# A change to a kernel

A Trainium2 kernel in Tile. Each change is traced through the code before it is run; then its result is given, and at the end why.

## The inputs

From the reference program:

~~~python
D_MODEL = 1024
BATCH = 1
SEQ = 2048
DEPTH = 1
N_META = 16
D_SSD = D_MODEL
SSD_HEAD_DIM = 64
SSD_HEADS = D_SSD // SSD_HEAD_DIM
SSD_GROUPS = 4
SSD_STATE = 128
SSD_CONV_K = 4
SSD_CHUNK = 128
SSD_CONV_DIM = D_SSD + 2 * SSD_GROUPS * SSD_STATE
GLA_HEADS = 4
GLA_DK = D_MODEL // 2
GLA_DV = D_MODEL
GLA_HEAD_K = GLA_DK // GLA_HEADS
GLA_HEAD_V = GLA_DV // GLA_HEADS
GLA_GATE_RANK = 16
GLA_GATE_TEMP = 16.0
GLA_CHUNK = 64
N_BRANCH = 2
D_BRANCH = D_MODEL
IN_WIDTHS = (
    D_SSD,
    SSD_CONV_DIM,
    SSD_HEADS,
    GLA_DK,
    GLA_DK,
    GLA_DV,
    GLA_DV,
    GLA_GATE_RANK,
    N_BRANCH * D_MODEL,
)
N_IN = sum(IN_WIDTHS)
EPS = 1e-6
kernel_name = "hybrid_ssd_gla_gated_merge"
_drawn_inputs = setup_inputs
def setup_inputs(seed: int = 0) -> dict:
    key = jax.random.key(seed)
    ks = jax.random.split(key, 16)
    f32 = jnp.float32
    nrm = jax.random.normal
    x = nrm(ks[0], (BATCH, SEQ, D_MODEL), f32)
    meta_tokens = nrm(ks[1], (N_META, D_MODEL), f32)
    norm_w = 1.0 + 0.02 * nrm(ks[2], (DEPTH, D_MODEL), f32)
    w_in = nrm(ks[3], (DEPTH, D_MODEL, N_IN), f32) * D_MODEL ** -0.5
    conv_w = nrm(ks[4], (DEPTH, SSD_CONV_K, SSD_CONV_DIM), f32) * SSD_CONV_K ** -0.5
    conv_b = 0.02 * nrm(ks[5], (DEPTH, SSD_CONV_DIM), f32)
    dt_init = jnp.exp(jax.random.uniform(ks[6], (DEPTH, SSD_HEADS), f32,
                                         minval=math.log(1e-3), maxval=math.log(1e-1)))
    dt_bias = dt_init + jnp.log(-jnp.expm1(-dt_init))
    a_log = jnp.log(jax.random.uniform(ks[7], (DEPTH, SSD_HEADS), f32, minval=1.0, maxval=16.0))
    d_skip = 1.0 + 0.1 * nrm(ks[8], (DEPTH, SSD_HEADS), f32)
    ssd_norm_w = 1.0 + 0.02 * nrm(ks[9], (DEPTH, D_SSD), f32)
    gla_gate_w2 = nrm(ks[10], (DEPTH, GLA_GATE_RANK, GLA_DK), f32) * GLA_GATE_RANK ** -0.5
    gla_gate_b = 0.5 * nrm(ks[11], (DEPTH, GLA_DK), f32)
    gla_norm_w = 1.0 + 0.02 * nrm(ks[12], (DEPTH, GLA_HEAD_V), f32)
    w_branch = nrm(ks[13], (DEPTH, N_BRANCH, D_BRANCH, D_MODEL), f32) * D_BRANCH ** -0.5
    w_out = nrm(ks[14], (DEPTH, D_MODEL, D_MODEL), f32) * D_MODEL ** -0.5
    final_norm_w = 1.0 + 0.02 * nrm(ks[15], (D_MODEL,), f32)
    return {"x": x, "meta_tokens": meta_tokens, "norm_w": norm_w, "w_in": w_in,
            "conv_w": conv_w, "conv_b": conv_b, "dt_bias": dt_bias, "a_log": a_log,
            "d_skip": d_skip, "ssd_norm_w": ssd_norm_w, "gla_gate_w2": gla_gate_w2,
            "gla_gate_b": gla_gate_b, "gla_norm_w": gla_norm_w, "w_branch": w_branch,
            "w_out": w_out, "final_norm_w": final_norm_w}
def setup_inputs(seed=0):
    import zlib
    import numpy as np
    out = dict(_drawn_inputs(seed))
    spreads = {}
    factors = {'norm_w': 3.013,
     'conv_b': 19.448,
     'ssd_norm_w': 200.0,
     'gla_norm_w': 106.192,
     'final_norm_w': 23.433,
     'd_skip': 62.073}
    for name, (base, spread) in spreads.items():
        noise = np.random.default_rng([zlib.crc32(name.encode()), seed]).standard_normal(out[name].shape)
        drawn = base * np.exp(spread * noise) if base else spread * noise
        out[name] = __import__('jax').numpy.asarray(drawn.astype(out[name].dtype))
    for name, factor in factors.items():
        out[name] = (out[name] * factor).astype(out[name].dtype)
    return out
~~~

## The kernel

This version passes the check below. Parts that the changes do not touch are left out, as marked.

~~~python
from contextlib import ExitStack, nullcontext
from itertools import chain
import concourse.bass as bass
import concourse.tile as tile
from concourse import mybir
from concourse._compat import with_exitstack
F32 = mybir.dt.float32
F32R = mybir.dt.float32r
BF16 = mybir.dt.bfloat16
U8 = mybir.dt.uint8
AF = mybir.ActivationFunctionType
ALU = mybir.AluOpType
P = 128
D = 1024
KT = 8
META = 16
BLK = 512
NCH = BLK // P
SG = 4
GH = 4
# ... lines 21 to 29 left out
LATE_G = 2
# ... lines 31 to 35 left out
T_GLA = 16
T_GATE = 32
@with_exitstack
def trunk_kernel(ctx: ExitStack, tc: tile.TileContext, xm, xmt, w_feat, w_tok, w_v3, w_zm, w_br, w_o,
# ... lines 40 to 42 left out
    nblk = seq // BLK
    cnt = [0]
    def mk(pool, shape, dt, tag, **kw):
        cnt[0] += 1
        return pool.tile(shape, dt, tag=tag, name=f"{tag}_{cnt[0]}", **kw)
    base = ctx.enter_context(tc.tile_pool(name="base", bufs=1))
    wdram = ctx.enter_context(tc.tile_pool(name="wdram", bufs=1, space=bass.MemoryType.DRAM))
# ... lines 50 to 52 left out
    def left(name):
        return wdram.tile([P, BLK], F32, tag=name, name=name, bufs=1)
    u_left = [[left(f"u_{b}_{kt}") for kt in range(KT)] for b in range(nblk)]
    y_left = [[[left(f"y{n}_{b}_{kt}") for kt in range(KT)] for b in range(nblk)] for n in range(2)]
    HB = BLK // 2
    UNIT = 2 * BLK
    nsb = seq // UNIT
    def make_sums(pool, tag, nb, braw, sums, j, c, store):
        cs = slice(c * HB, (c + 1) * HB)
        pair = [mk(pool, [P, 512], F32, tag, bufs=nb).rearrange("p (i c) -> p i c", i=2) for _ in range(2)]
        for r, (k, t) in zip((t[:, i] for t in pair for i in range(2)), ((0, 1), (0, 0), (1, 1), (1, 0))):
# ... lines 64 to 69 left out
        for dst, src in zip(sums, pair):
            store.dma_start(dst[j][:, :, cs], src)
    def new_sums(name):
        return [[wdram.tile([P, 2, BLK], F32, tag=f"{name}_t{i}_{j}", name=f"{name}_t{i}_{j}", bufs=1)
                 for j in range(4)] for i in range(2)]
    def braw_u(s):
        return lambda k, t: u_left[2 * s + t][k]
    def braw_y(n, s):
        return lambda k, t: y_left[n][2 * s + t][k]
    def braw_o(k, t):
        return w_o[t, :, k * BLK:(k + 1) * BLK]
# ... lines 81 to 96 stand in the diff
    uodd = inputs.enter_context(tc.tile_pool(name="uodd", bufs=KT))
    wpool = inputs.enter_context(tc.tile_pool(name="wpool", bufs=3))
    first = ctx.enter_context(ExitStack())
    def pool1(name, bufs):
        return first.enter_context(tc.tile_pool(name=name, bufs=bufs, side="right"))
    bpool, wk, sm, const = pool1("bpool", 1), pool1("wk", 2), pool1("sm", 4), pool1("const", 1)
    mk(bpool, [P, 8], F32, "pad")
    mk(spool, [P, 16], F32, "pad", bufs=1)
    pj = ctx.enter_context(tc.tile_pool(name="pj", bufs=3, space=bass.MemoryType.PSUM))
    pt = ctx.enter_context(tc.tile_pool(name="pt", bufs=3, space=bass.MemoryType.PSUM))
    pc = ctx.enter_context(tc.tile_pool(name="pc", bufs=2, space=bass.MemoryType.PSUM))
    def act_tile(dt=F32):
        return mk(wk, [P, 64 + BLK], dt, "act", bufs=NACT)
# ... lines 110 to 125 left out
    ones_t = mk(wk, [P, P], F32, "bt")
    nc.vector.memset(ones_t, 1.0)
    nc.scalar.activation(ones_r, ones_t, AF.Copy)
    s_ssd = const.tile([P, SG, 256], F32, name="s_ssd")
    s_gla = const.tile([P, GH, 256], F32, name="s_gla")
    tails = const.tile([P, 16, 3], F32, name="tails")
    nc.vector.memset(tails, 0.0)
    PAIRS = ("z12", "z3v0", "v12")
# ... lines 134 to 138 left out
    def load_w(key, src, off=0):
        if key in ready:
            return ready.pop(key)
        n = src.shape[-1]
        hl = whl_tile(off)[:, :, :n]
        if key in kept:
            nc.sync.dma_start(hl.bitcast(F32), kept[key])
        else:
            save(2)
            raw = raws.pop(key) if key in raws else load_raw(src)
            split_at[:] = [nc.scalar.activation(hl[:, 0], raw, AF.Copy)]
            with tc.issue_after(first_rows[0].ins) if key == "zm_0" else nullcontext():
                nc.gpsimd.tensor_tensor(hl[:, 1], raw, hl[:, 0].bitcast(F32), op=ALU.subtract)
            kept[key] = wdram.tile([P, 2, n], F32, tag="k_" + key, name="k_" + key, bufs=1)
            unsaved.append([(kept[key], hl.bitcast(F32))])
        return hl[:, 0], hl[:, 1]
    def load_half(i, j, q):
        cs = slice(j * 256, (j + 1) * 256)
        hl = whl_tile()
        save(2)
# ... lines 159 to 163 left out
        unsaved.append([])
        for k in range(2):
            key = f"{PAIRS[i]}_{2 * q + k}"
            if key not in kept:
                kept[key] = wdram.tile([P, 2, 512], F32, tag="k_" + key, name="k_" + key, bufs=1)
            unsaved[-1].append((kept[key][:, :, cs], hl[:, :, k * 256:(k + 1) * 256].bitcast(F32)))
# ... lines 170 to 175 left out
    def save(n):
        while len(unsaved) > n:
            for pair in unsaved.pop(0):
                nc.sync.dma_start(*pair)
    def accum(ps, stat, mov, first, last, **kw):
        (sh, sl), (mh, ml) = stat, mov
        nc.tensor.matmul(ps, sh, mh, start=first, stop=False, **kw)
        nc.tensor.matmul(ps, sh, ml, start=False, stop=False, **kw)
        nc.tensor.matmul(ps, sl, mh, start=False, stop=last, **kw)
    def proj_feat(key, src, segs, moving, part=(0, 1), pss=None, off=0):
# ... lines 186 to 194 left out
    def proj_tok(key, src, u, starts, banks, width=256, per=2, sub=None, pieces=2, off=0):
# ... lines 196 to 305 left out
    for _ in fetch_u(0):
# ... lines 307 to 318 left out
    hgw = const.tile([P, 2], F32, name="hgw")
    nc.vector.tensor_scalar(hgw, gla_w, 0.5, None, op0=ALU.mult)
# ... lines 321 to 354 left out
        o.zs, o.feats, o.vt, o.qk, o.gs = {}, {}, {}, {}, {h: [] for h in range(GH)}
# ... lines 356 to 371 left out
        nc.scalar.activation(e, e, AF.Exp, scale=-1.0)
# ... lines 373 to 382 left out
        ps = bank(pt, "pt")
        nc.tensor.matmul(ps[:, :nck * NH], tri, x.rearrange("p c h -> p (c h)"), start=True, stop=True)
        nc.vector.tensor_copy(tkc[:, :nck].rearrange("p c h -> p (c h)"), ps[:, :nck * NH])
        ps = bank(pt, "pt")
# ... lines 387 to 398 left out
        ps = bank(pt, "pt")
# ... lines 400 to 404 left out
    def gates(o):
        m0, tt, chunks, g_all = o.m0, o.tt, o.chunks, o.g_all
        ast = (act_tile(F32R) if m0 else mk(wk, [P, BLK], F32R, "sq", bufs=NSQ))[:48, :tt]
        for a, n in ([(0, META), (m0, BLK)] if m0 else [(0, BLK)]):
            ps = bank(pt, "pt")
            for i, (ca, cn) in enumerate(chunks):
                if a <= ca < a + n:
                    nc.tensor.transpose(ps[:48, ca - a:ca - a + cn], o.alr[:cn, i], ident[:cn, :cn])
            nc.scalar.activation(ast[:, a:a + n], ps[:48, :n], AF.Copy)
            nc.vector.tensor_tensor(ast[:32, a:a + n], ps[:32, :n], ast[:32, a:a + n].bitcast(F32),
                                    op=ALU.subtract)
            nc.scalar.activation(ast[:16, a:a + n], ps[:16, :n], AF.Copy)
        yield
        if not m0:
            yield
        for h2 in range(0, GH, 2):
            gmt = mk(wk, [P, 2, 32 + BLK], F32, "tok4", bufs=NT4)
            for h in (h2, h2 + 1):
                gm = gmt[:, h % 2, :tt]
                gb = gate_b[:, h:h + 1]
                for i, (a, n) in enumerate(o.segs_all):
                    ps = bank(*((pj, "pj") if m0 and i == 0 else (pt, "pt")))
                    nc.tensor.matmul(ps[:, :n], w2[:, h * P:(h + 1) * P], ast[:, a:a + n],
                                     start=True, stop=True)
                    nc.vector.tensor_scalar(gm[:, a:a + n], ps[:, :n], gb, 0.0, op0=ALU.add, op1=ALU.min)
                    evicted[:] = [nc.scalar.activation(g_all[:, h, a:a + n], ps[:, :n], AF.Abs, bias=gb)]
                if m0 and h == 2:
                    yield
            ga = g_all[:, h2:h2 + 2, :tt]
            nc.scalar.activation(ga, ga, AF.Exp, scale=-1.0)
            nc.scalar.activation(ga, ga, AF.Ln, bias=1.0)
            yield
            for h in (h2, h2 + 1):
                def sums(h=h):
                    nc.vector.tensor_tensor(gmt[:, h % 2, :tt], gmt[:, h % 2, :tt], g_all[:, h, :tt], op=ALU.subtract)
                    for a, n in chunks:
                        nc.vector.tensor_tensor_scan(g_all[:, h, a:a + n], ones[:, :n], gmt[:, h % 2, a:a + n], 0.0,
                                                     op0=ALU.mult, op1=ALU.add)
                if m0:
                    put_off.append(sums)
                else:
                    sums()
                yield
            if m0 and not h2:
                yield
# ... lines 450 to 453 left out
        nc.vector.scalar_tensor_tensor(dst, dst, 1.0, ps, op0=ALU.add, op1=ALU.mult)
# ... lines 455 to 475 left out
        for c, ps in enumerate(pss):
# ... lines 477 to 481 left out
    def proj_z3v0(o):
        pss = four_banks(o)
        yield from proj_tok("z3v0", w_tok[1], o.u, o.starts + [0] * o.ci0, list(enumerate(pss)), 512, 1, 256, 4)
        o.zs[3] = z_tile()
        v_tiles(o, 0)
        for c, ps in enumerate(pss[:NCH]):
            gate_z(o.zs[3][:, c], ps[:, :256])
            split(*[t[:, c] for t in o.vt[0]], ps[:, 256:])
        if o.m0:
            nc.vector.tensor_copy(s_gla[:META, 0], pss[NCH][:META, 256:])
        yield
    def proj_v12(o):
        pss = four_banks(o)
        yield from proj_tok("v12", w_tok[2], o.u, o.starts + [0] * o.ci0, list(enumerate(pss)), 512, 1, pieces=4)
        for h in (1, 2):
            v_tiles(o, h)
        if o.b == nblk - 1:
            begin(gla_scan(o, LATE_G))
        for c, ps in enumerate(pss[:NCH]):
            for i in range(2):
                split(*[t[:, c] for t in o.vt[1 + i]], ps[:, i * 256:(i + 1) * 256])
        if o.m0:
            for i in range(2):
                nc.vector.tensor_copy(s_gla[:META, 1 + i], pss[NCH][:META, i * 256:(i + 1) * 256])
        yield
# ... lines 507 to 510 left out
        for r, ps in enumerate(pss):
# ... lines 512 to 541 left out
    def ssd_scan(o, g):
# ... lines 543 to 573 left out
        held, intra, pair = {}, {}, []
# ... lines 575 to 602 left out
        def off(c):
# ... lines 604 to 615 left out
            nc.vector.tensor_tensor(yt[:, c], yo.rearrange("p a c -> p (a c)"), yt[:, c], op=ALU.add)
        def inside():
            for c0 in range(0, NCH, 2):
# ... lines 619 to 625 left out
                nc.vector.tensor_tensor(yt[:, c0:c0 + 2], yt[:, c0:c0 + 2], py, op=ALU.add)
        def gate(cs):
            nc.vector.tensor_tensor(yt[:, cs], yt[:, cs], o.zs[g][:, cs], op=ALU.mult)
        def square(c):
            with behind() if m0 else nullcontext():
                jk = mk(wk, [P, 256], BF16, "junk", bufs=1)
# ... lines 632 to 642 left out
        gate(slice(0, NCH - 1))
# ... lines 644 to 647 left out
        gate(slice(NCH - 1, NCH))
# ... lines 649 to 651 left out
        for c in range(NCH):
            nc.scalar.activation(yt[:, c], yt[:, c], AF.Identity, scale=r[:, c:c + 1])
# ... lines 654 to 656 left out
        for j in range(2):
# ... lines 658 to 660 left out
            yo = mk(wk, [P, BLK], F32, "gg", bufs=4)
            nc.scalar.activation(yo, ps, AF.Identity, scale=hsw[:, 2 * g + j:2 * g + j + 1])
            nc.scalar.dma_start(y_left[0][o.b][2 * g + j], yo)
    def proj_qk(o, h):
        t0 = T_GLA + 4 * h
        qs = act_tile()
        ps, = proj_feat(f"g{t0}", w_feat[t0], o.segs_real, o.mov, off=o.woff)
        evicted[:] = [nc.scalar.activation(qs[:, :BLK], ps, AF.Copy, scale=QSCALE)]
        yield
        kf = act_tile()
        for ps, (a, n) in zip(proj_feat(f"g{t0 + 1}", w_feat[t0 + 1], o.segs_all, o.mov, off=o.woff), o.segs_all):
            evicted[:] = [nc.scalar.activation(kf[:, a:a + n], ps[:, :n], AF.Copy)]
        o.qk[h] = qs, kf
        yield
    def proj_v(o, h):
        v_tiles(o, h)
        pss, places = halves_of(pj, "pj")
        if o.m0:
            pv5 = bank(pt, "pt")
            places.insert(0, (2, pv5[:, :256]))
        key, src = ("v3", w_v3) if h == GH - 1 else (((h + 3) // 2, (h + 3) % 2), None)
        yield from proj_tok(key, src, o.u, [0] * o.ci0 + o.starts, places, off=0 if o.m0 else 48)
        if o.b == nblk - 1:
            begin(gla_scan(o, h, True))
        if o.m0:
            nc.scalar.activation(s_gla[:META, h], pv5[:META, :256], AF.Copy)
        for r, ps in enumerate(pss):
            split(*[t[:, 2 * r:2 * r + 2].rearrange("p c f -> p (c f)") for t in o.vt[h]], ps)
        yield
    def gla_gates(o, h):
        t0 = T_GLA + 4 * h
        gs = o.gs[h]
        for j in range(2):
            args = f"g{t0 + 2 + j}", w_feat[t0 + 2 + j], o.segs_real, o.mov
            if o.b == nblk - 1 and h == GH - 1 and j:
                pss = proj_feat(*args, part=(0,))
                yield
                ps, = proj_feat(*args, part=(1,), pss=pss)
            else:
                ps, = proj_feat(*args, off=o.woff)
            gg = mk(wk, [P, BLK], F32, "gg", bufs=4)
# ... lines 702 to 714 stand in the diff
        k = kf[:, m0:tt]
        grc = gr.rearrange("p (c t) -> p c t", t=P)
        kd = act_tile()
        gl = mk(sm, [P, NCH + 1], F32, "gl")
        with behind() if m0 else nullcontext():
            nc.scalar.activation(gl[:, :NCH], grc[:, :, P - 1], AF.Copy, scale=ITEMP)
            if m0:
                nc.scalar.activation(gl[:, NCH:], gf[:, META - 1:META], AF.Copy, scale=ITEMP)
        if m0:
            nc.scalar.activation(kd[:, :META], gf[:, :META], AF.Exp, scale=-ITEMP, bias=gl[:, NCH:])
        for c in range(NCH):
            cs = slice(m0 + c * P, m0 + (c + 1) * P)
            nc.scalar.activation(kd[:, cs], gf[:, cs], AF.Exp, scale=-ITEMP, bias=gl[:, c:c + 1])
        nc.vector.tensor_tensor(kd[:, :tt], kd[:, :tt], kf[:, :tt], op=ALU.mult)
# ... lines 729 to 731 left out
        nc.scalar.activation(qg, gr, AF.Exp, scale=ITEMP)
        nc.vector.tensor_tensor(qg, qg, q, op=ALU.mult)
        xa = mk(wk, [P, 2, 64], F32, "xa", bufs=1)
        kqs = {}
        def level_in(half):
# ... lines 737 to 742 left out
            ex = mk(wk, [P, BLK], F32, "sq", bufs=NSQ)
            kq = mk(wk, [P, BLK], F32, "kq", bufs=NKQ)
# ... lines 745 to 748 left out
            nc.scalar.activation(ev[:, :, 0], ev[:, :, 0], AF.Exp, scale=-ITEMP)
            nc.scalar.activation(ev[:, :, 1], ev[:, :, 1], AF.Exp, scale=ITEMP)
# ... lines 751 to 756 left out
        held = {}
        def levels_out(*some):
            pl = {}
            for half in some:
# ... lines 761 to 763 left out
                kq = kqs.pop(half)
# ... lines 765 to 771 left out
            for half, p in pl.items():
                if half == 64:
                    xo = held["far"] = mk(wk, [P, 2, 64], F32, "c1", bufs=NC1)
                    nc.scalar.activation(xo, p, AF.Copy)
                elif half == 32:
                    nc.scalar.activation(xa, p, AF.Copy)
                else:
                    mi = msk[:, LEVELS.index(half), :64].unsqueeze(1).to_broadcast([P, 2, 64])
# ... lines 780 to 783 left out
        if m0:
            ps = bank(pt, "pt")
            nc.tensor.transpose(ps[:META, :P], kd[:, :META], ident)
            btm = mk(wk, [P, P], F32, "bt")
            nc.scalar.activation(btm[:META], ps[:META, :P], AF.Copy)
        kdt = []
        def turn_keys():
# ... lines 791 to 793 left out
            kdt.extend(beside_64("kdt") for _ in range(2))
            split(*[t.rearrange("p c t -> p (c t)") for t in kdt], ps)
        if not last:
# ... lines 797 to 805 left out
        nc.scalar.activation(pn, pn, AF.Exp, scale=ITEMP)
# ... lines 807 to 810 left out
        pd = mk(wk, [P, BLK], F32, "sq", bufs=NSQ)
        nc.vector.tensor_tensor(pd, q, k, op=ALU.mult)
        parts = []
        for src, n, tg, nb in ((pn.rearrange("p r b o -> p (r b o)"), 256, "c1", NC1), (pd, BLK, "sq", NSQ)):
            hl = [mk(wk, [P, n], F32R, tg, bufs=nb) for _ in range(2)]
            split(*hl, src)
            parts.append((hl, n))
# ... lines 818 to 827 left out
        if last:
            turn_keys()
        att = mk(wk, [P, NCH, P], F32, "sq", bufs=NSQ)
# ... lines 831 to 835 left out
        for hl, n in parts:
# ... lines 837 to 839 left out
            sums_.append(ps)
        near = sums_[0][:, :256].rearrange("p (r t) -> p r t", t=P)
        for rows, on in quads:
            nc.vector.copy_predicated(xa[rows], msk[rows, len(LEVELS), :64].unsqueeze(1).to_broadcast([64, 2, 64]),
                                      near[rows, :, on])
        for rows, on in quads:
# ... lines 846 to 850 left out
        atp = [beside_64("atp") for _ in range(2)]
        split(*[t[:, 0::2] for t in atp], att[:, 0::2])
        yield
        ps = bank(pt, "pt")
# ... lines 855 to 857 left out
        def advance(c0):
# ... lines 859 to 861 left out
            for i in range(2):
                c = c0 + i
                states.append(mk(wk, [P, 256], F32, "c1", bufs=NC1) if c < NCH - 1 else s_gla[:, h])
                nc.vector.scalar_tensor_tensor(states[c + 1], states[c], egl[:, c:c + 1], inc[:, i],
                                               op0=ALU.mult, op1=ALU.add)
# ... lines 867 to 869 left out
        ot = mk(wk, [P, NCH, 256], F32, "ot", bufs=1)
        ssq = mk(sm, [P, 4], F32, "ssq")
        for c0 in range(0, NCH, 2):
            two = range(c0, c0 + 2)
            po = bank(pc, "pc").rearrange("p (c f) -> p c f", c=2)
            for i, c in enumerate(two):
# ... lines 876 to 880 left out
            for i, c in enumerate(two):
                jk = mk(wk, [P, 256], BF16, "junk", bufs=1)
                nc.scalar.activation(jk, ot[:, c], AF.Square, accum_out=ssq[:, c:c + 1])
            yield
        with tc.issue_after(summed[-1].ins) if o.b == nblk - 1 and h == GH - 1 and summed else nullcontext():
            r = rstd_of(ssq, 4, 1.0 / 256)
        for c in range(NCH):
            scaled[:] = [nc.scalar.activation(ot[:, c], ot[:, c], AF.Identity, scale=r[:, c:c + 1])]
        yield
        if o.b == nblk - 1 and h == GH - 1:
            yield
        for j in range(2):
# ... lines 893 to 902 stand in the diff
    def step():
        running.extend(begun)
        begun.clear()
        for gen in list(running) if len(running) < 2 or not lastly else list(running)[::-1]:
            if next(gen, running) is running:
                running.remove(gen)
        while put_off:
            with tc.issue_after(convd[-1].ins):
                put_off.pop()()
    def beside_unit(key):
        for j in range(4):
# ... lines 914 to 939 stand in the diff
        loaded = []
        for n in range(KT + 1):
            if n < KT:
                raw = mk(wpool, [P, 512], F32, "wr", bufs=NWR)
                nc.sync.dma_start(raw, u_left[0][n])
                loaded.append(raw)
            if n:
                t = u_tile(0)[:, :, :BLK]
                split(t[:, 0], t[:, 1], loaded[n - 1])
                early_b[1 + (n - 1) // 4, (n - 1) % 4] = t
            yield
    ordered = ExitStack()
    ordered.enter_context(tc.manual_schedule(engines={mybir.EngineType.PE, mybir.EngineType.SP}))
    for b in range(nblk):
        o = new_block(b, next_u[b])
# ... lines 955 to 969 stand in the diff
                late_constants()
        save(0)
    inputs.close()
    def pool2(name, bufs, **kw):
        return ctx.enter_context(tc.tile_pool(name=name, bufs=bufs, reuse_waits="tile", **kw))
    bpl = {6: pool2("bops6", 4)}
    rpl = pool2("raws", 1)
    apl = pool2("aops", 6)
    bt_raws = {"early": (rpl, "br0", 2)}
    g_left = [[left(f"g_{b}_{i}") for i in range(16)] for b in range(nblk)]
    p_left = [[left(f"p_{b}_{d}") for d in range(KT)] for b in range(nblk)]
    m_left = [[wdram.tile([P, 4, BLK], F32, tag=f"m_{b}_{j}", name=f"m_{b}_{j}", bufs=1) for j in range(2)]
              for b in range(nblk)]
    class Stage:
        def __init__(self, name, key, npairs, araw, fetch, use):
            self.name, self.npairs, self.araw, self.fetch, self.use = name, npairs, araw, fetch, use
            self.braw, self.sums = sums[key]
            self.b, self.braws, self.a, self.araws, self.ps, self.snap = {}, {}, {}, {}, {}, {}
        def load_b(self, p, j):
# ... lines 989 to 991 left out
            if p in (7, 5, 3, 4) and self is stages[0]:
# ... lines 993 to 995 left out
            pool, tag, nb = bt_raws["early" if "all" not in bt_raws or (4 * PS.index(p) + j) % 3 == 2 else "all"]
# ... lines 997 to 1016 left out
        def sum_a(self, n):
            a11, a21, a22, a12 = self.araws.pop(n)
            s1, s2, s4 = [mk(rpl, [P, 4, P], F32, "as", bufs=NAS) for _ in range(3)]
            nc.gpsimd.tensor_tensor(s1, a21, a22, op=ALU.add)
# ... lines 1021 to 1023 left out
            self.a[n].update({3: s4, 4: a22, 5: s1, 6: s2, 7: a21})
        def sum_first(self, n):
            a11, a21, a22, a12 = self.araws[n]
            s1, s2 = [mk(rpl, [P, 4, P], F32, "as", bufs=NAS) for _ in range(2)]
            nc.gpsimd.tensor_tensor(s1, a21, a22, op=ALU.add)
            summed[:] = [nc.gpsimd.tensor_tensor(s2, s1, a11, op=ALU.subtract)]
            self.a[n].update({4: a22, 5: s1, 6: s2})
# ... lines 1031 to 1034 left out
        def sum_third(self, n, s2):
            a12 = self.araws.pop(n)[3]
# ... lines 1037 to 1039 left out
        def prep_a(self, n, p):
            src = self.a[n][p]
            t = mk(apl, [P, 2, 4, P], F32R, "a")
            with tc.issue_after(scaled[-1].ins) if n < 2 and p == 6 and self is stages[0] else nullcontext():
# ... lines 1044 to 1046 left out
        def product(self, n, p, early=False):
            key, pool, tag = {1: ("a", pj, "pj"), 6: ("a",) * 3, 5: ("a",) * 3, 3: ("a",) * 3, 2: ("c", pc, "pc"),
                              7: ("b", pt, "pt"), 4: ("b",) * 3}[p]
            if p in (1, 2, 7):
                self.ps[n, key] = bank(pool, tag)
            ps = self.ps[n, key]
            a = self.a[n][p]
            if (self, n, p) == order[-1]:
                for c in (slice(0, HB), slice(HB, BLK)):
# ... lines 1056 to 1059 left out
                    self.use(n, *DONE[p], ps, None, c)
# ... lines 1061 to 1069 left out
            if p in DONE:
                key, sn = {2: ("c", 1), 5: ("b", 5), 4: ("b", 6), 3: ("a", None)}[p]
                self.use(n, *DONE[p], self.ps[n, key], self.snap.get((n, sn)))
        def snapshot(self, n, p, early=False):
# ... lines 1074 to 1076 left out
            self.snap[n, p] = sn
    latest, later, order = [], [], []
    DONE = {2: (0, 0), 5: (1, 1), 4: (1, 0), 3: (0, 1)}
    stores = []
    def store(dst, src):
        stores.append((dst, src))
    def io():
        return mk(opl, [P, BLK], F32, "io", bufs=8)
    def total(ps, snap):
        if snap is None:
            return ps
# ... lines 1088 to 1101 stand in the diff
            d, b = 2 * n + i, 2 * s + t
            th = io()
            nc.sync.dma_start(th, g_left[b][nb * 8 + d])
            part = None
            if nb:
                part = io()
                nc.sync.dma_start(part, p_left[b][d])
            got[n, i, t] = th, part
        def use(n, i, t, ps, snap):
            d, b = 2 * n + i, 2 * s + t
            th, part = got.pop((n, i, t))
            x = total(ps, snap)
            nc.vector.scalar_tensor_tensor(th, th, 1.0, x, op0=ALU.add, op1=ALU.mult)
            if nb == 0:
                store(p_left[b][d], th)
            else:
                nc.vector.tensor_tensor(part, part, th, op=ALU.add)
                store(m_left[b][d // 4][:, d % 4], part)
        return Stage(f"br{nb}{s}", ("b", nb, s), 4,
                     lambda n, i, j: w_br[nb * 8 + 2 * n + i, :, j * BLK:(j + 1) * BLK].rearrange(
                         "p (k c) -> p k c", c=P), fetch, use)
    def out_stage():
        fns, res, ssq, at_once, unfinished = [], {}, {}, [], []
        def fetch(n, i, t):
            r0 = (2 * n + i) * P
            r = res[n, i, t] = io()
            nc.sync.dma_start(r, xm[META + r0:META + r0 + P, t * BLK:(t + 1) * BLK])
            if t and len(fns) < 2:
                for hf in range(2):
                    fns.append(mk(opl, [P, BLK], F32, "br", bufs=4))
                    nc.sync.dma_start(fns[hf], fnw[:, hf * BLK:(hf + 1) * BLK].to_broadcast([P, BLK]))
        def use(n, i, t, ps, snap, cols=None):
            r = res[n, i, t]
            if snap is not None and n >= seq // (2 * P) - 2:
                nc.vector.scalar_tensor_tensor(r, snap, 0.5, r, op0=ALU.mult, op1=ALU.add)
            else:
                ps = total(ps, snap)
# ... lines 1139 to 1145 left out
            latest[:] = [nc.vector.scalar_tensor_tensor(r[:, c], ps[:, c], 0.5, r[:, c], op0=ALU.mult, op1=ALU.add)]
            squared = nc.scalar.activation(jk[:, c], r[:, c], AF.Square, accum_out=q[:, k:k + 1])
            row = n, i, t
            if row == at_once[-1] or (first and (n, i) in [w[:2] for w in at_once[1:]]):
# ... lines 1150 to 1153 left out
                if k == 2:
                    with tc.issue_after(squared.ins):
                        finish(*unfinished.pop())
                    last = nc.vector.scalar_tensor_tensor(q[:, 0:1], q[:, 2:3], 1.0 / D, q[:, 0:1],
                                                          op0=ALU.mult, op1=ALU.add)
                    nc.gpsimd.tensor_tensor(q[:, 0:1], q[:, 0:1], mhalf[:, 0:1], op=ALU.pow)
                    with tc.issue_after(last.ins):
                        nc.vector.tensor_tensor(r[:, c], r[:, c], fns[t][:, c], op=ALU.mult)
                    finish(*row)
            elif row in at_once:
                scale(*row)
                if row == at_once[-2]:
                    unfinished.append(row)
                else:
                    finish(*row)
        def mean(q):
            nc.vector.tensor_tensor(q[:, 0:1], q[:, 0:1], q[:, 1:2], op=ALU.add)
            nc.vector.tensor_scalar(q[:, 0:1], q[:, 0:1], 1.0 / D, EPS, op0=ALU.mult, op1=ALU.add)
        def scale(n, i, t):
# ... lines 1173 to 1175 left out
        def finish(n, i, t):
            r0 = (2 * n + i) * P
            q = ssq[n, i][:, 0:1]
            early, late = res[n, i, 1 - t], res[n, i, t]
            if (n, i, t) in at_once[1:]:
                nc.scalar.activation(early, early, AF.Identity, scale=q)
                if (n, i, t) == at_once[-1]:
                    nc.vector.tensor_scalar(late, late, q, None, op0=ALU.mult)
                else:
                    nc.vector.scalar_tensor_tensor(late, late, q, fns[t], op0=ALU.mult, op1=ALU.mult)
            else:
                for o, fn in ((early, fns[1 - t]), (late, fns[t])):
                    nc.vector.scalar_tensor_tensor(o, o, q, fn, op0=ALU.mult, op1=ALU.mult)
            for hf, o in ((1 - t, early), (t, late)):
                store(out[r0:r0 + P, hf * BLK:(hf + 1) * BLK], o)
# ... lines 1191 to 1193 left out
        for i, (n, p) in enumerate(out_order):
            row = n, *DONE.get(p, (0, 0))
            if p in (3, 4) and i + 4 < len(out_order):
                later.append((i + 1, lambda row=row: behind(scale, *row)))
                later.append((i + 3, lambda row=row: behind(finish, *row)))
            elif p in (3, 4):
                at_once.append(row)
        return Stage("out", ("o",), seq // (2 * P),
                     lambda n, i, j: m_left[(2 * n + i) // 4][j][:, :, (2 * n + i) % 4 * P:((2 * n + i) % 4 + 1) * P],
                     fetch, use)
    PS = (1, 2, 6, 7, 5, 3, 4)
    def pairs_of(npairs, last=False):
        return [(n + i, p) for n in range(0, npairs, 2)
                for p in (PS[:5] + (4, 3) if last and n == npairs - 2 else PS) for i in range(2)]
    out_order = pairs_of(seq // (2 * P), True)
    stages = []
    for s in range(nsb):
        stages += [gate_stage(s), branch_stage(s, 0), branch_stage(s, 1)]
    stages.append(out_stage())
    begins = []
    for st in stages:
        begins.append(len(order))
        order += [(st, *np) for np in (out_order if st is stages[-1] else pairs_of(st.npairs))]
# ... lines 1217 to 1219 left out
    def at(pos, fn):
        pos = max(pos, -1)
        todo.setdefault(int(pos // 1), []).append((pos, fn))
    for i, (st, n, p) in enumerate(order):
        if p == 1 and i >= NEARLY:
            pos = i - LOAD + (n % 2)
            at(pos, lambda st=st, n=n: st.load_a(n))
            at(pos + (3 if i < 28 else 0), lambda st=st, n=n: st.sum_a(n))
    for si, st in enumerate(stages):
        for q in range(0 if si else 12, 28):
            p, j = PS[q // 4], q % 4
            pos = begins[si] - 12 + 0.8 * q if si else {3: -0.5, 4: 5.5, 5: 6.5, 6: 8.5}[q // 4]
            at(pos - (4 if si else 0.1 if q < 16 else 3), lambda st=st, p=p, j=j: st.load_b(p, j))
            at(pos, lambda st=st, p=p, j=j: st.prep_b(p, j))
    for i, (st, n, p) in enumerate(order):
        if i >= NEARLY:
            at(i - AHEAD if i >= AHEAD + NEARLY else -0.95 + 0.1 * i, lambda st=st, n=n, p=p: st.prep_a(n, p))
        if p in DONE:
# ... lines 1238 to 1245 stand in the diff
                    def gen():
                        yield from make_sums(opl, "io", 8, *sums[key], j, c, nc.scalar)
                    g = gen()
                    for k in range(3):
                        at(pos + 2 * k, lambda: next(g, None))
                begin_sums()
    def run(i):
        for _, fn in sorted(todo.get(i, []), key=lambda e: e[0]):
            fn()
    def flush(due):
        for dst, src in due:
            nc.scalar.dma_start(dst, src)
    st = stages[0]
    st.b.update(early_b)
    second = {}
    def first_sums(n):
        st.sum_first(n)
        second[n] = st.a[n][6]
    for n in range(2):
        at(-0.5, lambda n=n: st.sum_second(n))
        at(0, lambda n=n: st.sum_third(n, second[n]))
    def b_ops(j):
        st.load_b(6, j)
        st.prep_b(6, j)
    def early(n, p):
        st.product(n, p, True)
        flush(stores)
        stores.clear()
    between = {
        0: [lambda: st.load_a(0), lambda: st.load_a(1), lambda: st.load_b(6, 0), lambda: st.load_b(6, 1)],
        1: [],
        2: [lambda: st.prep_a(0, 1), lambda: st.prep_a(1, 1), lambda: first_sums(0), lambda: first_sums(1)],
        3: [lambda: early(0, 1), lambda: st.prep_a(0, 2)],
        4: [lambda: early(1, 1), lambda: st.prep_a(1, 2)],
        5: [lambda: early(0, 2), lambda: st.prep_b(6, 0), lambda: st.load_b(6, 2)],
        6: [lambda: early(1, 2), lambda: st.prep_b(6, 1), lambda: st.load_b(6, 3)],
        7: [lambda: st.prep_a(0, 6), lambda: st.prep_b(6, 2)],
        8: [lambda: st.prep_b(6, 3), lambda: early(0, 6), lambda: st.prep_a(1, 6)],
# ... lines 1284 to 1296 left out
    bpl.update({p: pool2(f"bops{p}", 4, side="right") for p in (7, 5, 3, 4)})
    opl, spl = pool2("outs", 1, side="right"), pool2("small", 4, side="right")
    bt_raws["all"] = opl, "br", 4
    for n in range(2):
        st.snapshot(n, 6)
# ... lines 1302 to 1304 left out
    for i, (st, n, p) in enumerate(order):
# ... lines 1306 to 1308 left out
        if i >= NEARLY:
            due, stores[:] = stores[:], []
            st.product(n, p)
            flush(due)
        run(i)
    early, late = stores[-2:]
    for (dst, src), q in zip(stores[:-2] + [late, early], [nc.sync] * (len(stores) - 1) + [nc.scalar]):
        q.dma_start(dst, src)
    run_out.close()
def _layout(inputs):
# ... lines 1319 to 1338 left out
    w_feat = tiles(np.concatenate(feat, axis=1), P)
# ... lines 1340 to 1376 left out
def kernel(**inputs):
# ... lines 1378 to 1382 left out
    for name, a in _layout(inputs).items():
        a = _np.ascontiguousarray(a)
        arrays[f"in_{name}"] = a
        args.append(nc.dram_tensor(f"in_{name}", a.shape, mybir.dt.from_np(a.dtype), kind="ExternalInput").ap())
    shape = inputs["x"].shape
    args.append(nc.dram_tensor("out_h", shape[1:], F32, kind="ExternalOutput").ap())
# ... lines 1389 to 1392 left out
~~~

## The check

Each version is built for the chip and then run in the instruction-level simulator with its race detector on. The run must end, and the outputs must be finite and agree with the reference within bounds. A version can fail by a data race, a semaphore race, a deadlock, NaN or inf, wrong values, a read of memory that it has not written, or a refusal by the build. The simulator fills memory that was never written with NaN and refuses most reads of bytes that still belong to an earlier tile. Tile gives a tile its slot at its first write; tiles of one tag take their slots in the order in which the code first writes them, while other ready work may be reordered; a deadlock over slots is found when the kernel is built.

## Change 1, to the kernel above

~~~diff
--- before.py
+++ after.py
@@ -81,16 +81,12 @@
     sums = {**{("g", s): (braw_u(s), new_sums(f"gate{s}")) for s in range(nsb)},
             **{("b", n, s): (braw_y(n, s), new_sums(f"br{n}{s}")) for n in range(2) for s in range(nsb)},
             ("o",): (braw_o, new_sums("out"))}
-    beside = {(1, 0): ("o",), (1, 4): ("g", 0)}
-    late = []
-    for s in range(nsb):
-        b = 2 * s + 2
-        if b < nblk:
-            beside.update({(b, 0): ("b", 0, s), (b, 4): ("b", 1, s)})
-        else:
-            late += [("b", 0, s), ("b", 1, s)]
-        if 0 < s:
-            beside[b - 1, 0] = ("g", s)
+    assert nblk == 4
+    beside = {(1, 0): ("o",), (1, 20): ("g", 0), (2, 6): ("b", 0, 0), (3, 0): ("g", 1)}
+    GATED_LATE = (tuple(range(GH)), (0, 1))
+    def gated_late(b, h):
+        return h in GATED_LATE[b // 2]
+    o_left = {(b, i): left(f"o_{b}_{i}") for b in range(nblk) for i in range(2 * GH) if gated_late(b, i // 2)}
     ueven = ctx.enter_context(tc.tile_pool(name="ueven", bufs=KT))
     inputs = ctx.enter_context(ExitStack())
     spool = inputs.enter_context(tc.tile_pool(name="spool", bufs=2))
@@ -702,13 +698,18 @@
             nc.scalar.activation(gg, ps, AF.Tanh, scale=0.5)
             nc.vector.scalar_tensor_tensor(gg, gg, 1.0, ps, op0=ALU.add, op1=ALU.mult)
             gs.append(gg)
+            if o.b:
+                save(0)
             yield
     def beside_64(tag):
         t = mk(wk, [P, 64 + BLK], F32R, tag, bufs=2)
         return t[:, 16:16 + BLK].rearrange("p (c t) -> p c t", t=P)
     def gla_scan(o, h, last=False):
         m0, tt = o.m0, o.tt
-        (qs, kf), gs = o.qk[h], o.gs[h]
+        qs, kf = o.qk[h]
+        gated = gated_late(o.b, h)
+        dst = [o_left[o.b, 2 * h + j] if gated else y_left[1][o.b][2 * h + j] for j in range(2)]
+        gs = o.gs[h]
         gf = o.g_all[:, h, :tt]
         gr = gf[:, m0:]
         q = qs[:, :BLK]
@@ -893,10 +894,14 @@
             ps = bank(pt, "pt")
             for c in range(NCH):
                 nc.tensor.transpose(ps[:, c * P:(c + 1) * P], ot[:, c, j * P:(j + 1) * P], ident)
-            nc.vector.scalar_tensor_tensor(gs[j], ps, hgw[:, j:j + 1], gs[j], op0=ALU.mult, op1=ALU.mult)
+            if gated:
+                gs.append(mk(wk, [P, BLK], F32, "gg", bufs=4))
+                nc.scalar.activation(gs[j], ps, AF.Identity, scale=hgw[:, j:j + 1])
+            else:
+                nc.vector.scalar_tensor_tensor(gs[j], ps, hgw[:, j:j + 1], gs[j], op0=ALU.mult, op1=ALU.mult)
         yield
         for j in range(2):
-            nc.scalar.dma_start(y_left[1][o.b][2 * h + j], gs[j])
+            nc.scalar.dma_start(dst[j], gs[j])
     running, begun, lastly, put_off = [], [], [], []
     def begin(gen):
         begun.append(gen)
@@ -914,26 +919,33 @@
             for c in range(2):
                 yield from make_sums(wpool, "wr", NWR, *sums[key], j, c, nc.scalar)
                 yield
+    SSD_AT = ((6, 12, 18, 24),) + ((6, 11, 17, 22),) * 3
+    GLA_AT = ((27, 32, 37, 42), (26, 31, 36, 41), (26, 31, 37, 43), (26, 31))
+    GATES_AT = (6, 7, 7, 7)
+    NEXT_AT = (20, 20, 22, 24)
+    PIECES = (40, 40, 44, 45)
+    carried = []
     def enter(pieces, o):
         b = o.b
-        total = 6 * (SG + GH) + (b == nblk - 1)
-        for n in range(total + 1):
-            i, r = divmod(n, 6)
-            if r == 0:
-                if i == 1 and b == 0:
-                    begin(gates(o))
-                if 0 < i <= SG:
-                    begin(ssd_scan(o, i - 1))
-                elif i > SG and not (b == nblk - 1 and i - SG > LATE_G):
-                    begin(gla_scan(o, i - SG - 1))
-                if (b, i) in beside:
-                    begin(beside_unit(beside[b, i]))
-            if b and n == 7:
+        total = PIECES[b]
+        for n in range(total + 1 if b == nblk - 1 else total):
+            if n == GATES_AT[b] and b == 0:
                 begin(gates(o))
-            if n == 6 * SG + (3 if b else 0):
+            if n in SSD_AT[b]:
+                begin(ssd_scan(o, SSD_AT[b].index(n)))
+            if carried and n == carried[0][0]:
+                begin(gla_scan(*carried.pop(0)[1]))
+            if n in GLA_AT[b]:
+                begin(gla_scan(o, GLA_AT[b].index(n)))
+            if (b, n) in beside:
+                begin(beside_unit(beside[b, n]))
+            if n == GATES_AT[b] and b:
+                begin(gates(o))
+            if n == NEXT_AT[b]:
                 begin(fetch_u(b + 1) if b + 1 < nblk else first_b())
             if n < total:
                 yield next(pieces)
+        carried.extend((at - total, (o, h)) for h, at in enumerate(GLA_AT[b]) if at >= total)
         assert next(pieces, pieces) is pieces
     early_b, summed, scaled = {}, [], []
     def first_b():
@@ -955,15 +967,15 @@
         last = b == nblk - 1
         if b == 0:
             pieces = chain(proj_zm(o), proj_conv(o, 0), *[p for g in range(1, SG) for p in (proj_z(o, g), proj_conv(o, g))],
-                           *[p for h in range(GH) for p in (proj_qk(o, h), proj_v(o, h), gla_gates(o, h))])
+                           *[p for h in range(GH) for p in (proj_qk(o, h), proj_v(o, h))])
         else:
             heads = ([proj_qk(o, 3), proj_v(o, 3), gla_gates(o, 2), gla_gates(o, 3)] if last
+                     else [proj_qk(o, 3), proj_v(o, 3)] if gated_late(b, 2)
                      else [gla_gates(o, 2), proj_qk(o, 3), proj_v(o, 3), gla_gates(o, 3)])
             pieces = chain(proj_zm(o), proj_conv(o, 0), proj_conv(o, 1), proj_z12(o), proj_conv(o, 2), proj_conv(o, 3),
-                           proj_z3v0(o), proj_qk(o, 0), gla_gates(o, 0), proj_qk(o, 1), gla_gates(o, 1),
-                           proj_qk(o, 2), proj_v12(o), *heads)
+                           proj_qk(o, 0), proj_z3v0(o), proj_qk(o, 1), proj_qk(o, 2), proj_v12(o), *heads)
         for n, _ in enumerate(enter(pieces, o)):
-            if n >= 6 * SG + 4 and last and not lastly:
+            if n >= 28 and last and not lastly:
                 lastly.append(1)
             step()
             if (b, n) == (0, 1):
@@ -1088,14 +1100,32 @@
         nc.vector.tensor_tensor(snap, snap, ps, op=ALU.add)
         return snap
     def gate_stage(s):
+        heads = GATED_LATE[s]
+        got = {}
+        def head(n):
+            return heads[n - 4] if 4 <= n < 4 + len(heads) else None
+        def mix(n):
+            return n if n < 4 else n - len(heads)
+        def weights(n, i, j):
+            t = T_GATE + 2 * mix(n) + i if head(n) is None else T_GLA + 4 * head(n) + 2 + i
+            return w_feat[t, :, j * BLK:(j + 1) * BLK].rearrange("p (k c) -> p k c", c=P)
+        def fetch(n, i, t):
+            if head(n) is not None:
+                y = got[n, i, t] = io()
+                nc.sync.dma_start(y, o_left[2 * s + t, 2 * head(n) + i])
         def use(n, i, t, ps, snap):
             x = total(ps, snap)
-            th = io() if snap is None else snap
+            if head(n) is None:
+                th = io() if snap is None else snap
+                nc.scalar.activation(th, x, AF.Tanh, scale=0.5)
+                store(g_left[2 * s + t][2 * mix(n) + i], th)
+                return
+            y, th = got.pop((n, i, t)), io()
             nc.scalar.activation(th, x, AF.Tanh, scale=0.5)
-            store(g_left[2 * s + t][2 * n + i], th)
-        return Stage(f"gate{s}", ("g", s), 8,
-                     lambda n, i, j: w_feat[T_GATE + 2 * n + i, :, j * BLK:(j + 1) * BLK].rearrange(
-                         "p (k c) -> p k c", c=P), lambda n, i, t: None, use)
+            nc.vector.scalar_tensor_tensor(th, th, 1.0, x, op0=ALU.add, op1=ALU.mult)
+            nc.gpsimd.tensor_tensor(y, y, th, op=ALU.mult)
+            store(y_left[1][2 * s + t][2 * head(n) + i], y)
+        return Stage(f"gate{s}", ("g", s), 8 + len(heads), weights, fetch, use)
     def branch_stage(s, nb):
         got = {}
         def fetch(n, i, t):
@@ -1238,8 +1268,10 @@
             at(i - 2, lambda st=st, n=n, p=p: st.fetch(n, *DONE[p]))
     for i, fn in later:
         at(begins[-1] + i, fn)
-    for key, st in zip(late, (stages[0], stages[-4])):
-        i, end = begins[stages.index(st)] + 9, begins[stages.index(st) + 1] - 16
+    later_sums = [(("b", 0, 1), 9, 54)]
+    for s in range(nsb):
+        later_sums.append((("b", 1, s), begins[3 * s] + 7 * (4 + len(GATED_LATE[s])) + 4, begins[3 * s + 2] - 20))
+    for key, i, end in later_sums:
         for j in range(4):
             for c in range(2):
                 def begin_sums(key=key, j=j, c=c, pos=i + (end - i) * (2 * j + c) / 8):
~~~

### Trace

1. The diff, in order.
 - `beside` is keyed by piece number. `late` goes. `GATED_LATE`, `gated_late` and the DRAM tiles `o_left` arrive.
 - `gla_gates` gains `save(0)` for `o.b > 0`.
 - `gla_scan` picks `dst`. A gated head evicts the scaled transpose to a fresh `gg` tile (4 slots) and stores it to `o_left`.
 - `enter` uses tables of piece numbers and a `carried` list.
 - The piece chains drop `gla_gates` for gated heads and move `proj_z3v0` behind `proj_qk(o, 0)`.
 - `gate_stage` grows to 8 + len(heads) pairs, with a `fetch`, `io` tiles, and stores to `y_left[1]`.
 - `later_sums` places three sets of sums in the second phase.

2. Do the piece counts fit `PIECES`? `proj_qk` yields 2, `gla_gates` 2, `proj_v` 2 and the four-piece projections 4; the old 24 + 4·6 = 48 agrees. Block 0 loses 4·2, leaving 40. Block 1: the old 48 was 22 + 4 + 8 + 2 + 4 + 8; dropping four gate pairs gives 40. Block 2 keeps heads 2 and 3: 44. Block 3 has one extra yield (`part=(0,)`): 45. All equal (40, 40, 44, 45), so `assert next(pieces, pieces) is pieces` holds.

3. Is every scan begun once, after its inputs? Block 0 has 27, 32, 37, and 42 ≥ 40 carried to piece 2 of block 1. Block 1 has 26, 31, 36, and 41 carried to piece 1 of block 2. Block 2 has 26, 31, 37, 43, all below 44. Block 3 has 26 and 31; `proj_v12` begins head `LATE_G` and `proj_v` head 3. `qk0` is pieces 22 and 23, `qk1` 28 and 29, `qk2` 30 and 31, each set before its scan starts.
 Values come later: `vt[0]` in piece 27 (scan 0's second step) and `vt[1]` in piece 35 (scan 1's fifth step). The old code had scan 1 at 36 and `v12` ending at 39, the fourth step. The first read of `o.vt` lies in left-out lines, after the levels and the attention. The printed part shows no read before `yield` past `split(*[t[:, 0::2] for t in atp]...)`. No fault is shown, but one more step is asked of it.

4. Does a carried scan meet the next block's `g_all`? `gates` begins at 7 and spends two yields before its first write to `g_all`, near step 9. The scan that began at 2 reads `gf` in its early segments. The number of `g_all` slots is left out; the printed reads come well before the scan's tail.

5. Weights of the remaining late gates: block 0 no longer loads `g{t0+2+j}`, so `kept` lacks these keys until block 2. There `load_w` takes the else branch, makes `kept[key]`, and appends to `unsaved`. `save(0)` then issues the `nc.sync` store, before block 3 reads `kept[key]`. Closed by `if o.b:` and its `save(0)`.

6. `gg` slots. In block 2, gates 2 take two slots at pieces 36 and 37 and gates 3 take two at 42 and 43, held until scans 2 and 3 end. Head 1's scan (from 31) now first writes its `gg` tiles near its end. If both gate pairs came first, all four slots would be held, the eviction of head 1 would wait on scan 2, and PE, kept in order, could stall for a `pt` bank.
 The yields before that eviction include one after `atp`, two in the output loop and one after `scaled`; earlier ones are partly left out. About ten segments put it near 40 to 42, before the second tile of gates 3. Even with one slot free, the first tile leaves by its own scalar DMA and the second follows. In block 3 the second tile of gates 3 comes at 44, 13 after the start. A narrow place that the printed lines do not show failing.

7. `gs` indexing: a gated head starts with an empty list and appends at j = 0, 1, so `gs[j]` exists. In block 3 scan 2 begins at piece 35 and gates 2 end at 41, the same six-piece distance as before (39 and 45). ACT reading PSUM `ps` with the `[P, 1]` scale `hgw` is a legal ACTIVATE.

8. First-phase sums. ("g",0) at (1,20) reads `u_left[0..1]`, of which `u_left[1]` is filled by `fetch_u(1)` begun at piece 20 of block 0. ("g",1) at (3,0) reads `u_left[3]`, begun at (2,22), 22 steps earlier against 21 before. ("b",0,0) at (2,6) reads `y_left[0][0..1]`; the last SSD scan of block 1 began at 22 of 40. At (1,20) the unit for ("o",) may still run about four steps beside a second unit on tag `wr`. Each unit's stores need only its own earlier loads, as far as printed, so no cycle closes.

9. Gate stage indices, s = 0: 12 pairs. n = 0..3 are mixing rows, n = 4..7 heads 0..3, and n = 8..11 map by `n - len(heads)` to 4..7, so `g_left` 0..15 is written in full. s = 1: heads at n = 4, 5, and n = 6..9 map to 4..7. `T_GLA + 4 * head(n) + 2 + i` equals the old `t0 + 2 + j`. `o_left[2 * s + t, 2 * head(n) + i]` exists for heads 0..3 in blocks 0, 1 and heads 0, 1 in blocks 2, 3. The product (tanh + 1)·x·(hgw·ps) is the old one regrouped.

10. Operands in `use`: DVE takes `th` from SBUF and `x` from PSUM or `snap`, so at most one PSUM tensor. `nc.gpsimd.tensor_tensor(y, y, th, ...)` has SBUF operands only; the Trainium skill's PSUM page forbids PSUM to GpSimd, and neither is PSUM.

11. Second-phase order. `begins` is 0, 84, 112, 140, 210, 238, 266. Heads of s = 0 occupy 28..55; the last store is appended at 55 and flushed at 56. ("b",1,0) begins at 7·8 + 4 = 60, ends by 92, and `load_b` of that stage starts at 112 − 12 − 4 = 96. For s = 1 the heads end at 140 + 41 = 181, flush 182, sums 186 to 218, first `load_b` 222. ("b",0,1) runs 9 to 54 for use near 194. The spacing of 4 fits three `next` calls two apart. `y_left` are Tile DRAM tiles, so store before load is ordered by semaphore.

12. `io`, eight slots. At `fetch` for i + 2: `y` of i, i + 1 and i + 2, one or two `th`, and the two sum tiles, about seven. `y(i)`'s store is traced in the next iteration's `flush(due)` and depends on no later SP load. Sums overlap only the gate stages and the starts of `br00` and `br01`, where `nb` is 0 and `fetch` takes one tile. The early products touch n = 0, 1 only, where `head` is None. No deadlock follows.

13. Weighing: no unwritten read, bad operand or wrong index was found. The riskiest new access is the load of `y_left[1]` for ("b",1,0), closed by the start at 60 after the flush at 56. What remains is possible rather than certain: a slot cycle over `gg` or other `wk` tags from the tighter piece timing, whose slot counts are mostly left out. The forecast is that the version passes, with a deadlock found at build as the likeliest failure.

Verdict before the run: it passes the check (chance of passing: 71 in 100).

### Result

The version passed the check.

## Why change 1 passed

A near version deadlocked:

~~~text
DeadlockException: Deadlock detected!
Tile whl_2086_11956 (needed by I-11957, InstDMACopy from kernel.py::141) is waiting for a slot of tag 'whl' of pool 'wpool' (bufs=4); all of that tag's slots are held by whl_2017_11651, whl_2027_11698, whl_2029_11716, whl_2085_11954.
If the tiles on a line above must be live at the same time, raise bufs= for their tag or give some of them another tag.
  line 1419, in kernel: with tile.TileContext(nc, schedule_with_timeline_sim=True) as tc:
~~~

From that version to this one:

~~~diff
--- before.py
+++ after.py
@@ -699,4 +699,6 @@
             nc.vector.scalar_tensor_tensor(gg, gg, 1.0, ps, op0=ALU.add, op1=ALU.mult)
             gs.append(gg)
+            if o.b:
+                save(0)
             yield
     def beside_64(tag):
~~~

The near version breaks at the split-weight tiles of tag `whl`. Without the gated heads' weights in block 0, the gate weights of heads 2 and 3 first pass through `load_w`'s `else` branch in block 2. Each appends its `hl` to `unsaved`, and a `whl` slot cannot be freed until the store that reads it is done. `save(2)` leaves two entries, and runs only when a weight is new. After head 2's gates come reloads through `nc.sync.dma_start(hl.bitcast(F32), kept[key])`, which call no `save`. Loads and stores both go on `nc.sync`, and `manual_schedule` names `SP`, so a reload waiting for a slot stands ahead of the store that would free it.

The near version lacks `if o.b:` and `save(0)` in `gla_gates`. Its message says that a DMA copy waits for a slot of `whl`, `bufs=4`, all four held; the line it names counts to that reload. The holders are likely unsaved gate weights together with tiles in use; the message does not say which. With `save(0)` before the `yield`, the stores enter SP's order before any later reload. The rule comes from the code's order and the message.

On a chip. No chip run of this version is shown, and a pass in the simulator leaves that open.

The trace in hindsight. The forecast was right, but by reasons that miss the real risk. No step asked what holds a `whl` slot.

Step 5 is right that the added `save(0)` issues the store before block 3, but it credits that line with the wrong need where it says the store is "Closed by `if o.b:` and its `save(0)`". The `save(0)` at the end of every block already puts those stores ahead of block 3's reloads; the added one is needed inside block 2, to free `whl` slots.

Step 13 looks for the likeliest cycle in "`gg` or other `wk` tags"; the near version's cycle is in `whl` of `wpool`.

The other counts hold. Steps 3, 4, 6 and 8 leaned on left-out lines. The result settles their doubts about `vt`, `g_all`, `gg` and `wr` for the build and simulator.

To carry over. When a change moves the first load of a cached weight into a phase of reloads, check that its deferred store enters the in-order queue before the reload that needs its slot.
